# A change to a kernel

A Trainium2 kernel in raw Bass. Each change is traced through the code before it is run; then its result is given, and at the end why.

## The inputs

From the reference program:

~~~python
D_MODEL = 1024
BATCH = 1
SEQ = 256
DEPTH = 1
CHUNK = 64
RNN_WIDTH = 1024
RNN_BLOCKS = 16
RNN_BLOCK_DIM = RNN_WIDTH // RNN_BLOCKS
CONV_WIDTH = 4
LRU_C = 8.0
FOX_HEADS = 16
FOX_HEAD_DIM = 64
FOX_WIDTH = FOX_HEADS * FOX_HEAD_DIM
QUERY_BLOCK = 128
N_BRANCHES = 2
IN_COLS = 2 * RNN_WIDTH + 3 * FOX_WIDTH + FOX_HEADS + N_BRANCHES * D_MODEL
N_EXPERTS = 32
TOP_K = 4
D_FF = 1024
SWIGLU_LIMIT = 7.0
SWIGLU_ALPHA = 1.702
RMS_EPS = 1e-6
kernel_name = "hybrid_rglru_fox_moe_block"
_drawn_inputs = setup_inputs
def setup_inputs(seed: int = 0) -> dict:
    key = jax.random.key(seed)
    ks = jax.random.split(key, 24)
    f32 = jnp.float32
    nrm = lambda k, shape, scale: jax.random.normal(k, shape, f32) * scale
    u = jax.random.uniform(ks[9], (RNN_WIDTH,), f32, 0.9, 0.999)
    sig_l = u ** (1.0 / LRU_C)
    lru_lambda = jnp.log(sig_l) - jnp.log1p(-sig_l)
    return {
        "x": nrm(ks[0], (BATCH, SEQ, D_MODEL), 1.0),
        "g_mix": 1.0 + nrm(ks[1], (D_MODEL,), 0.02),
        "w_in": nrm(ks[2], (D_MODEL, IN_COLS), D_MODEL ** -0.5),
        "conv_w": nrm(ks[3], (CONV_WIDTH, RNN_WIDTH), CONV_WIDTH ** -0.5),
        "conv_b": nrm(ks[4], (RNN_WIDTH,), 0.01),
        "w_rg": nrm(ks[5], (RNN_BLOCKS, RNN_BLOCK_DIM, RNN_BLOCK_DIM), RNN_BLOCK_DIM ** -0.5),
        "b_rg": nrm(ks[6], (RNN_WIDTH,), 0.01),
        "w_ig": nrm(ks[7], (RNN_BLOCKS, RNN_BLOCK_DIM, RNN_BLOCK_DIM), RNN_BLOCK_DIM ** -0.5),
        "b_ig": nrm(ks[8], (RNN_WIDTH,), 0.01),
        "lru_lambda": lru_lambda,
        "b_f": 2.0 + nrm(ks[10], (FOX_HEADS,), 0.1),
        "w_lru_out": nrm(ks[11], (RNN_WIDTH, D_MODEL), RNN_WIDTH ** -0.5),
        "w_fox_out": nrm(ks[12], (FOX_WIDTH, D_MODEL), FOX_WIDTH ** -0.5),
        "w_o": nrm(ks[13], (D_MODEL, D_MODEL), D_MODEL ** -0.5),
        "g_ffn": 1.0 + nrm(ks[14], (D_MODEL,), 0.02),
        "w_router": nrm(ks[15], (D_MODEL, N_EXPERTS), D_MODEL ** -0.5),
        "b_router": nrm(ks[16], (N_EXPERTS,), 0.01),
        "w_gate_up": nrm(ks[17], (N_EXPERTS, D_MODEL, 2 * D_FF), D_MODEL ** -0.5),
        "b_gate_up": nrm(ks[18], (N_EXPERTS, 2 * D_FF), 0.01),
        "w_down": nrm(ks[19], (N_EXPERTS, D_FF, D_MODEL), D_FF ** -0.5),
        "b_down": nrm(ks[20], (N_EXPERTS, D_MODEL), 0.01),
        "g_final": 1.0 + nrm(ks[21], (D_MODEL,), 0.02),
    }
def setup_inputs(seed=0):
    import zlib
    import numpy as np
    out = dict(_drawn_inputs(seed))
    spreads = {}
    factors = {'b_rg': 26.616, 'b_ig': 25.74, 'b_gate_up': 8.0, 'b_down': 8.0, 'g_final': 20.972}
    for name, (base, spread) in spreads.items():
        noise = np.random.default_rng([zlib.crc32(name.encode()), seed]).standard_normal(out[name].shape)
        drawn = base * np.exp(spread * noise) if base else spread * noise
        out[name] = __import__('jax').numpy.asarray(drawn.astype(out[name].dtype))
    for name, factor in factors.items():
        out[name] = (out[name] * factor).astype(out[name].dtype)
    return out
~~~

## The kernel

This version passes the check below. Parts that the changes do not touch are left out, as marked.

~~~python
import math
from contextlib import ExitStack
import numpy as np
import concourse.bass as bass
from concourse import mybir
F32 = mybir.dt.float32
F32R = mybir.dt.float32r
I32 = mybir.dt.int32
ALU = mybir.AluOpType
ACT = mybir.ActivationFunctionType
AX = mybir.AxisListType
P = 128
S, D = 256, 1024
TT = S // P
KT = D // P
HEADS, HD = 16, 64
N_EXP, TOP_K, FF = 32, 4, 1024
CONV = 4
RMS_EPS = 1e-6
LRU_C = 8.0
LIMIT, ALPHA = 7.0, 1.702
MASKED = -1e30
BIG = 3.0e38
CC = 256
CHUNK = 2048
RING = 12
MIX_RING = 8
SLOTS = 64
ROUNDS = S // SLOTS
PAIRS = N_EXP // 2
GU_CHUNKS, DN_CHUNKS = KT, KT // 2
EXP_CHUNKS = GU_CHUNKS + DN_CHUNKS
assert EXP_CHUNKS == RING
C_LRU, C_K, C_Q, C_V, C_LG, C_GL, C_GF, C_WL, C_WF, C_WO = (4 * i for i in range(10))
MIX_CHUNKS = 40
W_IN_COL = {C_LRU: 0, C_K: 3072, C_Q: 2048, C_V: 4096, C_LG: 1024, C_GL: 5136, C_GF: 6160}
F_COL = 5120
assert MIX_CHUNKS % MIX_RING == 0
EXTRA = (0, 1, 2, 8, 9)
NVEC = 80
V_GMIX, V_CONVW, V_CONVB, V_BRG, V_BIG, V_LAM, V_GFFN = 0, 8, 40, 48, 56, 64, 72
def hybrid_block(nc, x, g_mix, w_in, conv_w, conv_b, w_rg, b_rg, w_ig, b_ig, lru_lambda, b_f,
# ... lines 43 to 45 left out
    with ctx:
        def sb(name, shape, dt=F32):
            return ctx.enter_context(nc.sbuf_tensor(name, shape, dt))
        def bank(name):
            return ctx.enter_context(nc.psum_tensor(name, [P, 512], F32))
        def sem(name):
            return ctx.enter_context(nc.semaphore(name))
        def alias(name, shape, dt, at):
            return nc.alloc_sbuf_tensor_at(name, shape, dt, offset=at)
        BUF = 4 * CHUNK
        PADDED = 4 * KT * (S + CONV - 1)
# ... lines 57 to 59 left out
        def take(n=BUF):
            at = where[0]
            where[0] += n
            return at
# ... lines 64 to 67 left out
        x_sb = alias("x_sb", [P, TT, D], F32, take())
# ... lines 69 to 74 left out
        XC = alias("XC", [P, KT, S], F32, xc_at)
        r_at, i_at = take(), take()
        R = alias("R", [P, KT, S], F32, r_at)
        I = alias("I", [P, KT, S], F32, i_at)
        y_hi = alias("y_hi", [P, KT, S], F32R, r_at)
        y_lo = alias("y_lo", [P, KT, S], F32R, i_at)
        LG = alias("LG", [P, KT, S], F32, take())
        q_at = take()
        Q = alias("Q", [P, KT, S], F32, q_at)
        k_at = take()
        K = alias("K", [P, KT, S], F32, k_at)
        v_at = take()
        V = alias("V", [P, TT, D], F32, v_at)
        gl_at = take()
        GL = alias("GL", [P, KT, S], F32, gl_at)
        GF = alias("GF", [P, KT, S], F32, lp_at)
        L = sb("L", [P, 2, 3 * P])
        PT = sb("PT", [P, 2, 3 * P])
        causal = sb("causal", [P, 3 * P])
        ident = sb("ident", [P, P])
        pick = sb("pick", [P, N_EXP + 2])
        rest_row = sb("rest_row", [P, 1])
        same_half = sb("same_half", [P, P])
        rows = sb("rows", [NVEC, P])
        vec = sb("vec", [P, NVEC])
        wf = sb("wf", [P, KT, HEADS])
        wr = sb("wr", [P, KT, N_EXP])
        neg8 = sb("neg8", [HEADS, HEADS])
        iota = sb("iota", [P, 2, SLOTS])
        stat = sb("stat", [P, 96])
        lam = sb("lam", [P, 5, KT])
        bf = sb("bf", [HEADS, 1])
        brt = sb("brt", [P, N_EXP])
        epsc = sb("epsc", [P, 1])
        flag = sb("flag", [1, 4])
        flag_i = sb("flag_i", [1, 1], I32)
        cumf = sb("cumf", [HEADS, S])
        def flat(t):
            return t[:, :, :].rearrange("p a b -> p (a b)")
        wrg_bd = flat(GL)[:, 0:1024].rearrange("p (j o) -> p j o", j=KT)
        wig_bd = flat(GL)[:, 1024:2048].rearrange("p (j o) -> p j o", j=KT)
        fz = flat(LG)[0:HEADS, 0:2048].rearrange("p (n s) -> p n s", n=8)
        hT32 = XC
        mult = flat(lru_pad)[:, 0:2048].rearrange("p (j s) -> p j s", j=KT)
        xs = flat(K).rearrange("p (t d) -> p t d", t=TT)
        a_sq = flat(GL)[:, 0:2048].rearrange("p (j s) -> p j s", j=KT)
        mg = XC
        tmp = GL[:, 0:2, :]
        h2 = alias("h2", [P, TT, D], F32, hh_at)
# ... lines 124 to 130 left out
        gffn_b = flat(LG)[:, 0:1024]
# ... lines 132 to 138 left out
        Y = mo[:, 512:1024]
# ... lines 140 to 146 left out
        EW = N_EXP + TOP_K
# ... lines 148 to 158 left out
        ps = [bank("s0"), bank("s1")]
        pt, po = bank("pt"), bank("po")
        ga, gb = bank("ga"), bank("gb")
        ob = [po, ga]
        acc = [[ps[0], ps[1]], [pt, po]]
        loaded = [sem(f"slot{i}_loaded") for i in range(RING)]
        extra_loaded = {c: sem(f"extra{c}_loaded") for c in EXTRA}
        x_loaded = [sem(f"x{t}_loaded") for t in range(TT)]
        rows_loaded, gatew_loaded, small_loaded, late_loaded, gfin_loaded = (
            sem(n) for n in ("rows_loaded", "gatew_loaded", "small_loaded", "late_loaded", "gfin_loaded"))
        ident_ready, pick_ready, causal_ready, neg8_ready, iota_ready, tri_ready, ones_ready, gatew_zeroed = (
            sem(n) for n in ("ident_ready", "pick_ready", "causal_ready", "neg8_ready", "iota_ready", "tri_ready", "ones_ready",
                             "gatew_zeroed"))
        gp_step, act_step, dve_step = sem("gp_step"), sem("act_step"), sem("dve_step")
        chunk_done = sem("chunk_done")
        hi_ready, lo_dve_ready, lo_pool_ready = sem("hi_ready"), sem("lo_dve_ready"), sem("lo_pool_ready")
        act_evac, dve_evac = sem("act_evac"), sem("dve_evac")
        hT32_ready, hT_hi_ready, hT_lo_ready = sem("hT32_ready"), sem("hT_hi_ready"), sem("hT_lo_ready")
# ... lines 177 to 186 left out
        f_psum, f_exp, cum_ready, s_psum, logits_ready, exp_ready, p_ready, pt_psum, pt_ready, o_psum, o_evac = (
            sem(n) for n in ("f_psum", "f_exp", "cum_ready", "s_psum", "logits_ready", "exp_ready", "p_ready", "pt_psum",
                             "pt_ready", "o_psum", "o_evac"))
        sumsq2, sumsq2_ready, rms2, rs2_ready, h2_scaled, bgu_part_ready, bgu_split, rest_row_ready, h2T_psum, h2T_ready, router_psum, neg_top, exp_top, mask_ready, pos_psum = (
            sem(n) for n in ("sumsq2", "sumsq2_ready", "rms2", "rs2_ready", "h2_scaled", "bgu_part_ready", "bgu_split", "rest_row_ready", "h2T_psum", "h2T_ready", "router_psum", "neg_top",
                             "exp_top", "mask_ready", "pos_psum"))
        h2_ready = [sem(f"h2_ready{t}") for t in range(TT)]
# ... lines 194 to 205 left out
        def mixer_chunk_src(c):
            g = c // 4 * 4
            if g in W_IN_COL:
                w, col = w_in, W_IN_COL[g] + (c - g) * CC
            else:
                w, col = {C_WL: w_lru_out, C_WF: w_fox_out, C_WO: w_o}[g], (c - g) * CC
            return w[:, col:col + CC].rearrange("(k p) n -> p k n", p=P)
        @block.sync
        def _(sp):
            for t in range(TT):
                sp.dma_start(x_sb[:, t, :], x[0, t * P:(t + 1) * P, :]).then_inc(x_loaded[t], 16)
            for src, r0 in ((g_mix, V_GMIX), (conv_b, V_CONVB), (b_rg, V_BRG), (b_ig, V_BIG), (lru_lambda, V_LAM), (g_ffn, V_GFFN)):
                sp.dma_start(rows[r0:r0 + KT, :], src.rearrange("(j p) -> j p", p=P)).then_inc(rows_loaded, 16)
            sp.dma_start(rows[8:40, :], conv_w.rearrange("w (j p) -> (w j) p", p=P)).then_inc(rows_loaded, 16)
            for c in range(MIX_CHUNKS):
                if c == 2:
                    sp.dma_start(wf[:, :, :], w_in[:, F_COL:F_COL + HEADS].rearrange("(k p) n -> p k n", p=P)).then_inc(small_loaded, 16)
                    sp.dma_start(bf[:, :], b_f.rearrange("(h a) -> h a", a=1)).then_inc(small_loaded, 16)
                    sp.dma_start(wr[:, :, :], w_router.rearrange("(k p) n -> p k n", p=P)).then_inc(small_loaded, 16)
                    sp.dma_start(brt[:, :], b_router.rearrange("(a n) -> a n", a=1).broadcast_to([P, N_EXP])).then_inc(small_loaded, 16)
                if c >= MIX_RING:
                    sp.wait_ge(lo_dve_ready, c - MIX_RING + 1)
                    sp.wait_ge(lo_pool_ready, c - MIX_RING + 1)
                sp.dma_start(ring[:, c % MIX_RING, :].rearrange("p (k n) -> p k n", k=KT),
                             mixer_chunk_src(c)).then_inc(loaded[c % MIX_RING], 16)
            def load_chunk(e, c, buf, loaded_sem):
                if c < GU_CHUNKS:
                    src = w_gate_up[bass.ds(e, 1), c * P:(c + 1) * P, :].rearrange("e p n -> p (e n)")
                else:
                    j = c - GU_CHUNKS
                    src = w_down[bass.ds(e, 1), 2 * j * P:2 * (j + 1) * P, :].rearrange("e (i p) n -> p (e i) n", p=P)
                    buf = buf.rearrange("p (i n) -> p i n", i=2)
                sp.dma_start(buf, src).then_inc(loaded_sem, 16)
            def ring_after_split(e, c):
                sp.wait_ge(lo_dve_ready, MIX_CHUNKS - MIX_RING + c + 1)
                sp.wait_ge(lo_pool_ready, MIX_CHUNKS - MIX_RING + c + 1)
                load_chunk(e, c, ring[:, c, :], loaded[c])
            def load_extra(c):
                load_chunk(0, c, extra[c][:, :], extra_loaded[c])
# ... lines 245 to 265 left out
            def load_expert(e, first, chunks=range(EXP_CHUNKS)):
                for c in chunks:
                    sp.wait_ge(chunk_done, first + (c - RING + 1))
                    load_chunk(e, c, ring[:, c, :], loaded[c])
# ... lines 270 to 284 left out
        def _(g):
            steps = [0]
            def link(ins):
                steps[0] += 1
                ins.then_inc(gp_step, 1)
                g.wait_ge(gp_step, steps[0])
# ... lines 291 to 300 left out
            for r0 in range(0, P, N_EXP):
# ... lines 302 to 305 left out
                else:
                    ins.then_inc(pick_ready, 1)
            link(g.memset(same_half[:, :], 0.0))
            for h in (0, SLOTS):
                g.memset(same_half[h:h + SLOTS, h:h + SLOTS], 1.0).then_inc(pick_ready, 1)
                g.wait_ge(pick_ready, 2 + h // SLOTS)
            link(g.memset(causal[:, :], 0.0))
            for k0 in (0, 2 * P):
                g.affine_select(out=causal[:, k0:k0 + P], in_=causal[:, k0:k0 + P], compare_op=ALU.is_ge, fill=MASKED,
                                base=0, pattern=[[-1, P]], channel_multiplier=1).then_inc(causal_ready, 1)
            link(g.memset(neg8[:, :], 0.0))
            g.affine_select(out=neg8[:, :], in_=neg8[:, :], compare_op=ALU.not_equal, fill=-math.sqrt(HD), base=0,
                            pattern=[[-1, HEADS]], channel_multiplier=1).then_inc(neg8_ready, 1)
            g.iota(iota[:, :, :], pattern=[[0, 2], [1, SLOTS]], base=0, channel_multiplier=0,
                   allow_small_or_imprecise_dtypes=True).then_inc(iota_ready, 1)
            def split_upper(c):
                g.wait_ge(hi_ready, c + 1)
                src = ring[:, c % MIX_RING, :].rearrange("p (k n) -> p k n", k=KT)
                g.tensor_tensor(w_lo[c % 2][:, KT // 2:, :], src[:, KT // 2:, :], w_hi[c % 2][:, KT // 2:, :].bitcast(F32),
                                ALU.subtract).then_inc(lo_pool_ready, 1)
            for c in range(30):
                split_upper(c)
            g.wait_ge(ylru_ready, 1)
            g.dma_start(gffn_b, g_ffn.rearrange("(a n) -> a n", a=1).broadcast_to([P, D])).then_inc(late_loaded, 16)
            g.dma_start(bdn, b_down[:, :]).then_inc(late_loaded, 16)
            g.wait_ge(o_hi_ready, 1)
            g.tensor_tensor(hT_lo[:, 0:6, :], Q[:, 0:6, :], hT_hi[:, 0:6, :].bitcast(F32), ALU.subtract).then_inc(o_lo_ready, 1)
            for c in range(30, 34):
                split_upper(c)
# ... lines 335 to 352 left out
        def _(act):
            steps = [0]
            def link(ins):
                steps[0] += 1
                ins.then_inc(act_step, 1)
                act.wait_ge(act_step, steps[0])
# ... lines 359 to 364 left out
            def evac(c):
                g, j = c // 4 * 4, c % 4
                act.wait_ge(chunk_done, c + 1)
                src = pj[c % 2][:, :].rearrange("p (a s) -> p a s", a=2)
                if g == C_V:
                    dst = V[:, :, j * CC:(j + 1) * CC]
                elif g == C_LRU:
                    dst = lru_pad[:, 2 * j:2 * j + 2, CONV - 1:]
                else:
                    dst = {C_K: K, C_Q: Q, C_LG: LG, C_GL: GL, C_GF: GF}[g][:, 2 * j:2 * j + 2, :]
                act.activation(dst, src, ACT.Identity).then_inc(act_evac, 1)
            def split(c):
                act.wait_ge(loaded[c % MIX_RING], 16 * (c // MIX_RING + 1))
                if c >= 2:
                    act.wait_ge(chunk_done, c - 1)
                act.activation(w_hi[c % 2][:, :, :], ring[:, c % MIX_RING, :].rearrange("p (k n) -> p k n", k=KT),
                               ACT.Identity).then_inc(hi_ready, 1)
            def after_chunk(c):
                if c + 2 < MIX_CHUNKS:
                    split(c + 2)
                if c < C_WL:
                    evac(c)
            split(0)
            for j in range(4):
                act.wait_ge(hT32_ready, 2 * j + 2)
                act.activation(hT_hi[:, 2 * j:2 * j + 2, :], hT32[:, 2 * j:2 * j + 2, :], ACT.Identity).then_inc(hT_hi_ready, 1)
            split(1)
            for c in range(4):
                after_chunk(c)
            act.wait_ge(f_psum, 1)
            act.wait_ge(small_loaded, 64)
            link(act.activation(fz[:, 0, :], ga[0:HEADS, 0:S], ACT.Identity, bias=bf[:, 0:1]))
            link(act.activation(fz[:, 1, :], fz[:, 0, :], ACT.Abs))
            act.activation(fz[:, 2, :], fz[:, 1, :], ACT.Exp, scale=-1.0).then_inc(f_exp, 1)
            act.wait_ge(lam_abs, 1)
            act.activation(lam[:, 1, :], lam[:, 0, :], ACT.Exp, scale=-1.0).then_inc(lam_exp, 1)
            for j in range(KT):
                after_chunk(C_K + j)
                act.wait_ge(gates_psum, j + 1)
                b = (ga, gb)[j % 2]
                act.activation(R[:, j, :], b[:, 0:S], ACT.Sigmoid, bias=vec[:, V_BRG + j:V_BRG + j + 1]).then_inc(ri_ready, 1)
                act.activation(I[:, j, :], b[:, S:2 * S], ACT.Sigmoid, bias=vec[:, V_BIG + j:V_BIG + j + 1]).then_inc(ri_ready, 1)
            act.wait_ge(loga_ready, KT)
            act.activation(mult, R[:, :, :], ACT.Tanh).then_inc(tanh_ready, 1)
# ... lines 409 to 476 left out
                def hg_copy(b):
                    act.wait_ge(gathered, b + 1)
                    act.activation(hg[:, 0:KT // 2, :, :], ga[:, :].rearrange("p (k i s) -> p k i s", i=2, s=SLOTS),
                                   ACT.Identity).then_inc(hg_ready, 1)
                def sigmoid_of(n):
                    act.wait_ge(gate_ready, n + 1)
                    act.activation(sig, gate, ACT.Sigmoid, scale=ALPHA).then_inc(sig_ready, 1)
                def moves_of(n):
                    act.wait_ge(act_transposed, n + 1)
                    act.activation(actT, ga[:, :].rearrange("p (j h s) -> p j h s", h=2, s=SLOTS), ACT.Identity).then_inc(actT_ready, 1)
                    act.wait_ge(chunk_done, n * EXP_CHUNKS + MIX_CHUNKS + EXP_CHUNKS)
                    act.activation(Y, gb[:, :], ACT.Identity).then_inc(y_ready, 1)
# ... lines 489 to 509 left out
            for t in range(TT):
# ... lines 511 to 515 left out
                act.activation(stat[:, 64 + t:65 + t], stat[:, 66 + t:67 + t], ACT.Sqrt, scale=1.0 / D,
                               bias=epsc[:, 0:1]).then_inc(rms3, 1)
        @block.vector
        def _(dve):
            v = nc.vector
            steps = [0]
            def link(ins):
                steps[0] += 1
                ins.then_inc(dve_step, 1)
                dve.wait_ge(dve_step, steps[0])
            v.memset(epsc[:, :], RMS_EPS).then_inc(eps_ready, 1)
            for i in range(4):
                v.memset(rest_row[i * N_EXP:(i + 1) * N_EXP, :], float(i % 2)).then_inc(rest_row_ready, 1)
            dve.wait_ge(x_loaded[1], 16)
            v.tensor_tensor_reduce(out=flat(XC)[:, 0:D], in0=x_sb[:, 1, :], in1=x_sb[:, 1, :], scale=1.0, scalar=0.0,
                                   op0=ALU.mult, op1=ALU.add, accum_out=stat[:, 1:2]).then_inc(sumsq_ready, 1)
            dve.wait_ge(rms_ready, 1)
            link(v.reciprocal(stat[:, 4:6], stat[:, 2:4]))
            for t in range(TT):
                v.tensor_scalar(xs[:, t, :], x_sb[:, t, :], stat[:, 4 + t:5 + t], None, ALU.mult).then_inc(xs_ready, 1)
            v.memset(lru_pad[:, :, 0:CONV - 1], 0.0).then_inc(pad_ready, 1)
            dve.wait_ge(vec_psum, 1)
            v.tensor_copy(vec[:, :], ga[:, 0:NVEC]).then_inc(vec_ready, 1)
            dve.wait_ge(vec_ready, 1)
            dve.wait_ge(sumsq_ready, TT)
            def split_lower(c):
                dve.wait_ge(hi_ready, c + 1)
                src = ring[:, c % MIX_RING, :].rearrange("p (k n) -> p k n", k=KT)
                v.tensor_tensor(w_lo[c % 2][:, 0:KT // 2, :], src[:, 0:KT // 2, :], w_hi[c % 2][:, 0:KT // 2, :].bitcast(F32),
                                ALU.subtract).then_inc(lo_dve_ready, 1)
            def hT_rest(j):
                dve.wait_ge(hT_hi_ready, j + 1)
                v.tensor_tensor(hT_lo[:, 2 * j:2 * j + 2, :], hT32[:, 2 * j:2 * j + 2, :],
                                hT_hi[:, 2 * j:2 * j + 2, :].bitcast(F32), ALU.subtract).then_inc(hT_lo_ready, 1)
            split_lower(0)
            for j in range(KT):
                dve.wait_ge(hT_psum, j // 2 + 1)
                v.tensor_scalar(hT32[:, j, :], (ps[0], ps[1], pt, po)[j // 2][:, S * (j % 2):S * (j % 2) + S],
                                vec[:, V_GMIX + j:V_GMIX + j + 1], None, ALU.mult).then_inc(hT32_ready, 1)
                if j in (3, 5, 7):
                    hT_rest(j // 2 - 1)
            hT_rest(3)
            split_lower(1)
            link(v.scalar_tensor_tensor(lam[:, 0, :], vec[:, V_LAM:V_LAM + KT], -1.0, vec[:, V_LAM:V_LAM + KT], ALU.mult, ALU.max))
            v.tensor_copy(lam[:, 1, :], lam[:, 0, :]).then_inc(lam_abs, 1)
            dve.wait_ge(small_loaded, 64)
            v.tensor_tensor(wr[:, :, :], wr[:, :, :], vec[:, V_GFFN:V_GFFN + KT].unsqueeze(2).broadcast_to([P, KT, N_EXP]),
                            ALU.mult).then_inc(wr_ready, 1)
            dve.wait_ge(pad_ready, 1)
            dve.wait_ge(f_psum, 1)
            for c in range(4):
                split_lower(c + 2)
# ... lines 568 to 585 left out
            def half_log1p(e, y, w, q):
                link(v.tensor_scalar(w, e, 2.0, None, ALU.add))
                link(v.reciprocal(w, w))
                link(v.tensor_tensor(y, e, w, ALU.mult))
                link(v.tensor_tensor(w, y, y, ALU.mult))
                link(v.tensor_scalar(q, w, 1.0 / 15.0, None, ALU.mult))
                for k in (13, 11, 9, 7, 5, 3):
                    link(v.scalar_tensor_tensor(q, q, 1.0 / k, w, ALU.add, ALU.mult))
                link(v.scalar_tensor_tensor(q, q, 1.0, y, ALU.add, ALU.mult))
# ... lines 595 to 599 left out
            dve.wait_ge(f_exp, 1)
            half_log1p(fz[:, 2, :], fz[:, 3, :], fz[:, 4, :], fz[:, 5, :])
            split_lower(7)
            link(v.tensor_scalar(fz[:, 3, :], fz[:, 0, :], 0.0, None, ALU.min))
            link(v.scalar_tensor_tensor(fz[:, 4, :], fz[:, 5, :], -2.0, fz[:, 3, :], ALU.mult, ALU.add))
            link(v.memset(fz[:, 6, :], 1.0))
            v.tensor_tensor_scan(cumf[:, :], fz[:, 6, :], fz[:, 4, :], 0.0, ALU.mult, ALU.add).then_inc(cum_ready, 1)
            for j in range(KT):
                if j >= 2:
                    split_lower(C_K + 2 + j)
                dve.wait_ge(ri_ready, 2 * j + 1)
                v.tensor_scalar(R[:, j, :], R[:, j, :], lam[:, 0, j:j + 1], None, ALU.mult).then_inc(loga_ready, 1)
            dve.wait_ge(cum_ready, 1)
            def merge_lru(c):
                dve.wait_ge(gl_ready, 1)
                dve.wait_ge(chunk_done, C_WL + c + 1)
                v.tensor_tensor(mg[:, 2 * c:2 * c + 2, :], pj[c % 2][:, :].rearrange("p (a s) -> p a s", a=2),
                                GL[:, 2 * c:2 * c + 2, :], ALU.mult).then_inc(dve_evac, 1)
# ... lines 618 to 679 left out
            for c in range(4):
# ... lines 681 to 688 left out
                v.tensor_tensor(y_lo[:, 2 * c:2 * c + 2, :], mg[:, 2 * c:2 * c + 2, :],
                                y_hi[:, 2 * c:2 * c + 2, :].bitcast(F32), ALU.subtract).then_inc(m_lo_ready, 1)
                split_lower(C_WF + c + 2)
            for c in range(4):
# ... lines 693 to 695 left out
                v.tensor_tensor(x_sb[:, :, c * CC:(c + 1) * CC], x_sb[:, :, c * CC:(c + 1) * CC],
                                pj[c % 2][:, :].rearrange("p (a s) -> p a s", a=2), ALU.add).then_inc(dve_evac, 1)
            link(v.memset(lg[:, :, 0:TOP_K], BIG))
            link(v.memset(comb[:, :, N_EXP:], 0.0))
            link(v.memset(pos[:, :, :], -1.0))
            dve.wait_ge(sumsq2, 8)
            v.tensor_reduce(stat[:, 20:22], stat[:, 48:56].rearrange("p (t c) -> p t c", t=TT), AX.X, ALU.add).then_inc(sumsq2_ready, 1)
            dve.wait_ge(rms2, 1)
            v.reciprocal(stat[:, 26:28], stat[:, 22:24]).then_inc(rs2_ready, 1)
            dve.wait_ge(rs2_ready, 1)
            dve.wait_ge(late_loaded, 96)
            v.scalar_tensor_tensor(h2[:, 1, :], x_sb[:, 1, :], stat[:, 27:28], gffn_b, ALU.mult, ALU.mult).then_inc(h2_ready[1], 1)
            dve.wait_ge(router_psum, 1)
            for t in range(TT):
                link(v.scalar_tensor_tensor(lg[:, t, TOP_K:], ga[:, t * N_EXP:(t + 1) * N_EXP], stat[:, 26 + t:27 + t],
                                            brt[:, :], ALU.mult, ALU.add))
            for t in range(TT):
                link(v.max(top8[:, t, :], lg[:, t, :]))
            v.tensor_scalar(stat[:, 30:32], top8[:, :, TOP_K], -1.0, None, ALU.mult).then_inc(neg_top, 1)
            for t in range(TT):
                link(v.match_replace(rep[:, t, :], top8[:, t, :], lg[:, t, :], -BIG))
            v.tensor_tensor(msk, rep[:, :, TOP_K:], lg[:, :, TOP_K:], ALU.not_equal).then_inc(mask_ready, 1)
            dve.wait_ge(mask_ready, 1)
            dve.wait_ge(pos_psum, 1)
            link(v.scalar_tensor_tensor(pos[:, :, 0:N_EXP], ga[:, 256:256 + TT * N_EXP].rearrange("p (t e) -> p t e", t=TT),
                                        1.0, msk, ALU.add, ALU.mult))
            link(v.tensor_scalar(pos[:, :, 0:N_EXP], pos[:, :, 0:N_EXP], -1.0, None, ALU.add))
            def combine_weights():
                dve.wait_ge(exp_top, TT)
                link(v.tensor_tensor(expw, expw, msk, ALU.mult))
                link(v.reduce_sum(stat[:, 32:34], expw, AX.X))
                link(v.reciprocal(stat[:, 34:36], stat[:, 32:34]))
                v.tensor_tensor(comb[:, :, 0:N_EXP], expw, stat[:, 34:36].unsqueeze(2).broadcast_to([P, TT, N_EXP]),
                                ALU.mult).then_inc(comb_ready, 1)
                dve.wait_ge(comb_ready, 1)
            def find_overflow():
                dve.wait_ge(maxT_psum, 1)
                link(v.reduce_max(flag[0:1, 0:1], po[0:1, 0:P], AX.X))
                link(v.tensor_scalar(flag[0:1, 1:2], flag[0:1, 0:1], float(SLOTS) - 0.5, None, ALU.is_gt))
                v.tensor_copy(flag_i[0:1, 0:1], flag[0:1, 1:2]).then_inc(flag_ready, 1)
            def build_sel(e):
                v.tensor_tensor(sel, iota[:, :, :].rearrange("p a s -> p (a s)").unsqueeze(1).unsqueeze(1).broadcast_to([P, TT, 2, P])
                                , pos[:, :, bass.ds(e, 2)].unsqueeze(3).broadcast_to([P, TT, 2, P]),
                                ALU.is_equal).then_inc(sel_ready, 1)
            def weigh_sel(e):
                v.tensor_tensor(selW, sel, comb[:, :, bass.ds(e, 2)].unsqueeze(3).broadcast_to([P, TT, 2, P]),
                                ALU.mult).then_inc(sel_ready, 1)
            def build_onehot(e):
                v.tensor_tensor(onehot[:, :, :], pick[:, bass.ds(e, 2)].unsqueeze(2).broadcast_to([P, 2, P]),
                                same_half[:, :].unsqueeze(1).broadcast_to([P, 2, P]), ALU.mult).then_inc(onehot_ready, 1)
# ... lines 746 to 748 left out
                def glu_of(n):
                    c0 = n * 2
                    dve.wait_ge(chunk_done, n * EXP_CHUNKS + MIX_CHUNKS + GU_CHUNKS)
                    v.tensor_scalar(gate, pj[0][:, :], LIMIT, None, ALU.min).then_inc(gate_ready, 1)
                    v.tensor_scalar(up, pj[1][:, :], LIMIT, -LIMIT, ALU.min, ALU.max).then_inc(moe_step, 1)
                    dve.wait_ge(gate_ready, n + 1)
                    dve.wait_ge(sig_ready, n + 1)
                    v.tensor_tensor(glu, gate, sig, ALU.mult).then_inc(moe_step, 1)
                    dve.wait_ge(moe_step, c0 + 2)
                    v.scalar_tensor_tensor(prod, up, 1.0, glu, ALU.add, ALU.mult).then_inc(act_ready, 1)
                def hg_copy(b):
                    dve.wait_ge(gathered, b + 1)
                    v.tensor_copy(hg[:, KT // 2:, :, :], gb[:, :].rearrange("p (k i s) -> p k i s", i=2, s=SLOTS)).then_inc(hg_ready, 1)
# ... lines 762 to 811 left out
        def _(pe):
# ... lines 813 to 824 left out
            def free_pj(c):
                if c - 2 >= C_WL:
                    pe.wait_ge(dve_evac, c - 1 - C_WL)
                elif c >= 2:
                    pe.wait_ge(act_evac, c - 1)
            def chunk(c):
                g = c // 4 * 4
                b = c % 2
                a_hi, a_lo = (y_hi, y_lo) if g in (C_WL, C_WO) else (hT_hi, hT_lo)
                pe.wait_ge(hi_ready, c + 1)
                pe.wait_ge(lo_dve_ready, c + 1)
                pe.wait_ge(lo_pool_ready, c + 1)
                free_pj(c)
                for a in range(2):
                    for k in range(KT):
                        if c == 0 and a == 0 and k % 2 == 0:
                            pe.wait_ge(hT_lo_ready, k // 2 + 1)
                        if c == C_WO and a == 0 and k % 2 == 0:
                            pe.wait_ge(m_hi_ready, k // 2 + 1)
                            pe.wait_ge(m_lo_ready, k // 2 + 1)
                        for n, (w, x_) in enumerate(((w_hi, a_hi), (w_hi, a_lo), (w_lo, a_hi))):
                            if g in (C_V, C_WO):
                                lhs, rhs = x_[:, k, a * P:(a + 1) * P], w[b][:, k, :]
                            else:
                                lhs, rhs = w[b][:, k, a * P:(a + 1) * P], x_[:, k, :]
                            last = mm(pj[b][:, a * S:(a + 1) * S], lhs, rhs, start=(k == 0 and n == 0),
                                      stop=(k == KT - 1 and n == 2))
                last.then_inc(chunk_done, 1)
            chunk(0)
            pe.wait_ge(hT32_ready, KT)
            pe.wait_ge(vec_ready, 1)
            pe.wait_ge(small_loaded, 64)
            for k in range(KT):
                last = mm(ga[0:HEADS, 0:S], wf[:, k, :], hT32[:, k, :], start=(k == 0), stop=(k == KT - 1))
            last.then_inc(f_psum, 1)
            for c in range(1, C_K):
                chunk(c)
            for j in range(KT):
                chunk(C_K + j)
                if j == 0:
# ... lines 865 to 871 left out
                mm(b[:, 0:S], wrg_bd[:, j, :], XC[:, j, :], start=True, stop=True)
                mm(b[:, S:2 * S], wig_bd[:, j, :], XC[:, j, :], start=True, stop=True).then_inc(gates_psum, 1)
            for s in range(HEADS + 2):
                if s < HEADS:
                    if s == 0:
                        pe.wait_ge(cum_ready, 1)
                        pe.wait_ge(neg8_ready, 1)
                    if s % 4 == 0:
                        pe.wait_ge(act_evac, C_Q + s // 4 + 1)
                    if s >= 2:
                        pe.wait_ge(logits_ready, s - 1)
                    j, r0 = s // 2, HD * (s % 2)
                    for q, (c0, n) in enumerate(((0, P), (P, 2 * P))):
                        mm(ps[s % 2][:, c0:c0 + n], Q[r0:r0 + HD, j, q * P:(q + 1) * P], K[r0:r0 + HD, j, 0:n],
                           start=True, stop=False)
                        last = mm(ps[s % 2][:, c0:c0 + n], neg8[:, s:s + 1].broadcast_to([HEADS, P]), cumf[:, 0:n],
                                  start=False, stop=True)
                    last.then_inc(s_psum, 1)
                if C_V + s == C_WL:
                    pe.wait_ge(y_hi_ready, 1)
                    pe.wait_ge(y_lo_ready, 1)
                chunk(C_V + s)
                if 1 <= s <= HEADS:
# ... lines 895 to 897 left out
                    for b in range(3):
                        last = nc.tensor.transpose(pt[:, b * P:(b + 1) * P], L[:, (s - 1) % 2, b * P:(b + 1) * P], ident[:, :])
                    last.then_inc(pt_psum, 1)
                if s >= 2:
                    h = s - 2
# ... lines 903 to 921 left out
            def x2_transpose(c):
                pe.wait_ge(dve_evac, C_WO - C_WL + c + 1)
                for j in range(2):
                    for t in range(TT):
                        last = nc.tensor.transpose(acc[c // 2][c % 2][:, j * S + t * P:j * S + (t + 1) * P],
                                                   x_sb[:, t, (2 * c + j) * P:(2 * c + j + 1) * P], ident[:, :])
                last.then_inc(h2T_psum, 1)
            def route(c, t):
                for k in (2 * c, 2 * c + 1):
                    last = mm(ga[:, t * N_EXP:(t + 1) * N_EXP], h2T[:, k, t * P:(t + 1) * P], wr[:, k, :], start=(k == 0),
                              stop=(k == KT - 1))
                return last
# ... lines 934 to 949 left out
            def transpose_combine():
                pe.wait_ge(comb_ready, 1)
                for t in range(TT):
                    last = nc.tensor.transpose(pt[0:N_EXP, t * P:(t + 1) * P], comb[:, t, 0:N_EXP], ident[:, :])
                last.then_inc(combT_psum, 1)
                pe.wait_ge(maxp_ready, 1)
                nc.tensor.transpose(po[0:1, 0:P], stat[:, 36:37], ident[:, :]).then_inc(maxT_psum, 1)
            def open_sums():
                pe.wait_ge(combT_ready, 1)
                pe.wait_ge(flag_ready, 1)
                for t in range(TT):
                    for h in range(2):
                        mm(acc[t][h][:, :], combT[:, t * P:(t + 1) * P], bdn[:, h * 512:(h + 1) * 512], start=True, stop=True,
                           skip_group_check=True)
            def expert_round(b0, n0, t0, first=False):
                def gather():
                    for k in range(KT):
                        for t in range(TT):
                            last = mm((ga, gb)[k // 4][:, k % 4 * P:(k % 4 + 1) * P], h2[:, t, k * P:(k + 1) * P],
                                      sel[:, t, :, 0:SLOTS], start=(t == 0), stop=(t == TT - 1))
                    last.then_inc(gathered, 1)
                def chunk_here(n, c, peeled):
                    if peeled and c in EXTRA:
                        pe.wait_ge(extra_loaded[c], 16)
                        return extra[c]
                    uses = MIX_CHUNKS // MIX_RING if c < MIX_RING else 0
                    pe.wait_ge(loaded[c], n * 16 + 16 * (uses + (c not in EXTRA)))
                    return ring[:, c, :]
                def gate_up(n, i, peeled=False):
                    for b in range(2):
                        mm(pj[b][:, :], onehot[:, i, :], bgu[:, b * 512:(b + 1) * 512], start=True, stop=False)
                    for c in range(GU_CHUNKS):
                        w = chunk_here(n, c, peeled)
                        for q in range(4):
                            h = SLOTS * (q % 2)
                            last = mm(pj[q // 2][h:h + SLOTS, :], hg[:, c, i, :], w[:, q * 512:(q + 1) * 512],
                                      start=False, stop=(c == GU_CHUNKS - 1))
                        last.then_inc(chunk_done, 1)
                def down(n, peeled=False):
                    pe.wait_ge(act_ready, n + 1)
                    for j in range(4):
                        last = nc.tensor.transpose(ga[:, j * P:(j + 1) * P], prod[:, j * P:(j + 1) * P], ident[:, :])
                    last.then_inc(act_transposed, 1)
                    pe.wait_ge(actT_ready, n + 1)
                    for c in range(DN_CHUNKS):
                        w = chunk_here(n, GU_CHUNKS + c, peeled)
                        for a in range(2):
                            f = 2 * c + a
                            for q in range(2):
                                h = SLOTS * q
                                last = mm(gb[h:h + SLOTS, :], actT[:, f % 4, f // 4, :],
                                          w[:, a * D + q * 512:a * D + (q + 1) * 512], start=(f == 0), stop=(f == KT - 1))
                        last.then_inc(chunk_done, 1)
                def scatter(n, i):
                    pe.wait_ge(y_ready, n + 1)
                    for t in range(TT):
                        for q in range(2):
                            h = SLOTS * q
                            last = mm(acc[t][q][:, :], selWT[h:h + SLOTS, i, t * P:(t + 1) * P], Y[h:h + SLOTS, :],
                                      start=False, stop=True, skip_group_check=True)
                        last.then_inc(scattered, 1)
                pe.wait_ge(sel_ready, b0 * 2 + 1)
                if first:
                    for t in range(TT):
                        pe.wait_ge(h2_ready[t], 1)
                gather()
                if first:
                    transpose_combine()
                    pe.wait_ge(bgu_split, 1)
                def pair(p, peeled=False):
                    n, b = p * 2 + n0, p + b0
                    pe.wait_ge(hg_ready, b * 2 + 2)
                    pe.wait_ge(onehot_ready, b + 1)
                    gate_up(n, 0, peeled)
                    if peeled:
                        open_sums()
                    pe.wait_ge(sel_ready, b * 2 + 2)
                    for i in range(2):
                        for t in range(TT):
                            last = nc.tensor.transpose(gb[:, (i * TT + t) * P:(i * TT + t + 1) * P], selW[:, t, i, :], ident[:, :])
                    last.then_inc(selw_transposed, 1)
                    pe.wait_ge(selwt_ready, p + t0 + 1)
                    down(n, peeled)
                    scatter(n, 0)
                    gate_up(n + 1, 1)
                    pe.wait_ge(sel_ready, b * 2 + 3)
                    gather()
                    pe.wait_ge(hg_ready, b * 2 + 4)
# ... lines 1038 to 1049 left out
_INS = ["x", "g_mix", "w_in", "conv_w", "conv_b", "w_rg", "b_rg", "w_ig", "b_ig", "lru_lambda", "b_f", "w_lru_out",
        "w_fox_out", "w_o", "g_ffn", "w_router", "b_router", "w_gate_up", "b_gate_up", "w_down", "b_down", "g_final"]
def kernel(**inputs):
# ... lines 1053 to 1056 left out
    for name in _INS:
        a = np.ascontiguousarray(inputs[name])
        arrays[f"in_{name}"] = a
        args.append(nc.dram_tensor(f"in_{name}", a.shape, mybir.dt.from_np(a.dtype), kind="ExternalInput").ap())
    out = nc.dram_tensor("out_0", inputs["x"].shape, F32, kind="ExternalOutput").ap()
# ... lines 1062 to 1065 left out
~~~

## The check

Each version is built for the chip and then run in the instruction-level simulator with its race detector on. The run must end, and the outputs must be finite and agree with the reference within bounds. A version can fail by a data race, a semaphore race, a deadlock, NaN or inf, wrong values, a read of memory that it has not written, or a refusal by the build. The simulator fills memory that was never written with NaN and refuses most reads of bytes that still belong to an earlier tile.

## Change 1, to the kernel above

~~~diff
--- before.py
+++ after.py
@@ -14,6 +14,7 @@
 TT = S // P
 KT = D // P
 HEADS, HD = 16, 64
+F_REST, F_ROWS = 32, 48
 N_EXP, TOP_K, FF = 32, 4, 1024
 CONV = 4
 RMS_EPS = 1e-6
@@ -78,7 +79,8 @@
         I = alias("I", [P, KT, S], F32, i_at)
         y_hi = alias("y_hi", [P, KT, S], F32R, r_at)
         y_lo = alias("y_lo", [P, KT, S], F32R, i_at)
-        LG = alias("LG", [P, KT, S], F32, take())
+        lg_at = take()
+        LG = alias("LG", [P, KT, S], F32, lg_at)
         q_at = take()
         Q = alias("Q", [P, KT, S], F32, q_at)
         k_at = take()
@@ -97,23 +99,26 @@
         same_half = sb("same_half", [P, P])
         rows = sb("rows", [NVEC, P])
         vec = sb("vec", [P, NVEC])
-        wf = sb("wf", [P, KT, HEADS])
+        wf = sb("wf", [P, KT, F_ROWS])
         wr = sb("wr", [P, KT, N_EXP])
-        neg8 = sb("neg8", [HEADS, HEADS])
+        neg8 = sb("neg8", [F_ROWS, HEADS])
+        neg8_r = sb("neg8_r", [F_ROWS, HEADS], F32R)
         iota = sb("iota", [P, 2, SLOTS])
         stat = sb("stat", [P, 96])
         lam = sb("lam", [P, 5, KT])
-        bf = sb("bf", [HEADS, 1])
+        bf = sb("bf", [F_ROWS, 1])
         brt = sb("brt", [P, N_EXP])
         epsc = sb("epsc", [P, 1])
         flag = sb("flag", [1, 4])
         flag_i = sb("flag_i", [1, 1], I32)
-        cumf = sb("cumf", [HEADS, S])
+        cumf_r = sb("cumf_r", [F_ROWS, S], F32R)
         def flat(t):
             return t[:, :, :].rearrange("p a b -> p (a b)")
         wrg_bd = flat(GL)[:, 0:1024].rearrange("p (j o) -> p j o", j=KT)
         wig_bd = flat(GL)[:, 1024:2048].rearrange("p (j o) -> p j o", j=KT)
-        fz = flat(LG)[0:HEADS, 0:2048].rearrange("p (n s) -> p n s", n=8)
+        fz = flat(LG)[0:F_ROWS, 0:2048].rearrange("p (n s) -> p n s", n=8)
+        cumf = fz[:, 7, :]
+        cumf_part = alias("cumf_part", [F_ROWS, S], F32R, lg_at + 5 * 4 * S)
         hT32 = XC
         mult = flat(lru_pad)[:, 0:2048].rearrange("p (j s) -> p j s", j=KT)
         xs = flat(K).rearrange("p (t d) -> p t d", t=TT)
@@ -166,8 +171,8 @@
         x_loaded = [sem(f"x{t}_loaded") for t in range(TT)]
         rows_loaded, gatew_loaded, small_loaded, late_loaded, gfin_loaded = (
             sem(n) for n in ("rows_loaded", "gatew_loaded", "small_loaded", "late_loaded", "gfin_loaded"))
-        ident_ready, pick_ready, causal_ready, neg8_ready, iota_ready, tri_ready, ones_ready, gatew_zeroed = (
-            sem(n) for n in ("ident_ready", "pick_ready", "causal_ready", "neg8_ready", "iota_ready", "tri_ready", "ones_ready",
+        ident_ready, pick_ready, causal_ready, neg8_ready, iota_ready, f_zeroed, tri_ready, ones_ready, gatew_zeroed = (
+            sem(n) for n in ("ident_ready", "pick_ready", "causal_ready", "neg8_ready", "iota_ready", "f_zeroed", "tri_ready", "ones_ready",
                              "gatew_zeroed"))
         gp_step, act_step, dve_step = sem("gp_step"), sem("act_step"), sem("dve_step")
         chunk_done = sem("chunk_done")
@@ -219,8 +224,10 @@
             sp.dma_start(rows[8:40, :], conv_w.rearrange("w (j p) -> (w j) p", p=P)).then_inc(rows_loaded, 16)
             for c in range(MIX_CHUNKS):
                 if c == 2:
-                    sp.dma_start(wf[:, :, :], w_in[:, F_COL:F_COL + HEADS].rearrange("(k p) n -> p k n", p=P)).then_inc(small_loaded, 16)
-                    sp.dma_start(bf[:, :], b_f.rearrange("(h a) -> h a", a=1)).then_inc(small_loaded, 16)
+                    sp.wait_ge(f_zeroed, 2)
+                    for r0 in (0, F_REST):
+                        sp.dma_start(wf[:, :, r0:r0 + HEADS], w_in[:, F_COL:F_COL + HEADS].rearrange("(k p) n -> p k n", p=P)).then_inc(small_loaded, 16)
+                        sp.dma_start(bf[r0:r0 + HEADS, :], b_f.rearrange("(h a) -> h a", a=1)).then_inc(small_loaded, 16)
                     sp.dma_start(wr[:, :, :], w_router.rearrange("(k p) n -> p k n", p=P)).then_inc(small_loaded, 16)
                     sp.dma_start(brt[:, :], b_router.rearrange("(a n) -> a n", a=1).broadcast_to([P, N_EXP])).then_inc(small_loaded, 16)
                 if c >= MIX_RING:
@@ -314,7 +321,9 @@
                 g.affine_select(out=causal[:, k0:k0 + P], in_=causal[:, k0:k0 + P], compare_op=ALU.is_ge, fill=MASKED,
                                 base=0, pattern=[[-1, P]], channel_multiplier=1).then_inc(causal_ready, 1)
             link(g.memset(neg8[:, :], 0.0))
-            g.affine_select(out=neg8[:, :], in_=neg8[:, :], compare_op=ALU.not_equal, fill=-math.sqrt(HD), base=0,
+            link(g.affine_select(out=neg8[:, :], in_=neg8[:, :], compare_op=ALU.not_equal, fill=-math.sqrt(HD), base=0,
+                                 pattern=[[-1, HEADS]], channel_multiplier=1))
+            g.affine_select(out=neg8[:, :], in_=neg8[:, :], compare_op=ALU.not_equal, fill=-math.sqrt(HD), base=-F_REST,
                             pattern=[[-1, HEADS]], channel_multiplier=1).then_inc(neg8_ready, 1)
             g.iota(iota[:, :, :], pattern=[[0, 2], [1, SLOTS]], base=0, channel_multiplier=0,
                    allow_small_or_imprecise_dtypes=True).then_inc(iota_ready, 1)
@@ -392,8 +401,8 @@
             for c in range(4):
                 after_chunk(c)
             act.wait_ge(f_psum, 1)
-            act.wait_ge(small_loaded, 64)
-            link(act.activation(fz[:, 0, :], ga[0:HEADS, 0:S], ACT.Identity, bias=bf[:, 0:1]))
+            act.wait_ge(small_loaded, 96)
+            link(act.activation(fz[:, 0, :], ga[0:F_ROWS, 0:S], ACT.Identity, bias=bf[:, 0:1]))
             link(act.activation(fz[:, 1, :], fz[:, 0, :], ACT.Abs))
             act.activation(fz[:, 2, :], fz[:, 1, :], ACT.Exp, scale=-1.0).then_inc(f_exp, 1)
             act.wait_ge(lam_abs, 1)
@@ -524,8 +533,11 @@
                 ins.then_inc(dve_step, 1)
                 dve.wait_ge(dve_step, steps[0])
             v.memset(epsc[:, :], RMS_EPS).then_inc(eps_ready, 1)
+            v.memset(wf[:, :, HEADS:F_REST], 0.0).then_inc(f_zeroed, 1)
+            v.memset(bf[:, :], 0.0).then_inc(f_zeroed, 1)
             for i in range(4):
                 v.memset(rest_row[i * N_EXP:(i + 1) * N_EXP, :], float(i % 2)).then_inc(rest_row_ready, 1)
+            dve.wait_ge(rest_row_ready, 4)
             dve.wait_ge(x_loaded[1], 16)
             v.tensor_tensor_reduce(out=flat(XC)[:, 0:D], in0=x_sb[:, 1, :], in1=x_sb[:, 1, :], scale=1.0, scalar=0.0,
                                    op0=ALU.mult, op1=ALU.add, accum_out=stat[:, 1:2]).then_inc(sumsq_ready, 1)
@@ -558,7 +570,7 @@
             split_lower(1)
             link(v.scalar_tensor_tensor(lam[:, 0, :], vec[:, V_LAM:V_LAM + KT], -1.0, vec[:, V_LAM:V_LAM + KT], ALU.mult, ALU.max))
             v.tensor_copy(lam[:, 1, :], lam[:, 0, :]).then_inc(lam_abs, 1)
-            dve.wait_ge(small_loaded, 64)
+            dve.wait_ge(small_loaded, 96)
             v.tensor_tensor(wr[:, :, :], wr[:, :, :], vec[:, V_GFFN:V_GFFN + KT].unsqueeze(2).broadcast_to([P, KT, N_EXP]),
                             ALU.mult).then_inc(wr_ready, 1)
             dve.wait_ge(pad_ready, 1)
@@ -603,7 +615,11 @@
             link(v.tensor_scalar(fz[:, 3, :], fz[:, 0, :], 0.0, None, ALU.min))
             link(v.scalar_tensor_tensor(fz[:, 4, :], fz[:, 5, :], -2.0, fz[:, 3, :], ALU.mult, ALU.add))
             link(v.memset(fz[:, 6, :], 1.0))
-            v.tensor_tensor_scan(cumf[:, :], fz[:, 6, :], fz[:, 4, :], 0.0, ALU.mult, ALU.add).then_inc(cum_ready, 1)
+            link(v.tensor_tensor_scan(cumf, fz[:, 6, :], fz[:, 4, :], 0.0, ALU.mult, ALU.add))
+            link(v.tensor_scalar(cumf_part[:, :], cumf, rest_row[0:F_ROWS, 0:1], None, ALU.mult))
+            dve.wait_ge(neg8_ready, 1)
+            link(v.tensor_copy(neg8_r[:, :], neg8[:, :]))
+            v.tensor_tensor(cumf_r[:, :], cumf, cumf_part[:, :].bitcast(F32), ALU.subtract).then_inc(cum_ready, 1)
             for j in range(KT):
                 if j >= 2:
                     split_lower(C_K + 2 + j)
@@ -703,8 +719,6 @@
             dve.wait_ge(rms2, 1)
             v.reciprocal(stat[:, 26:28], stat[:, 22:24]).then_inc(rs2_ready, 1)
             dve.wait_ge(rs2_ready, 1)
-            dve.wait_ge(late_loaded, 96)
-            v.scalar_tensor_tensor(h2[:, 1, :], x_sb[:, 1, :], stat[:, 27:28], gffn_b, ALU.mult, ALU.mult).then_inc(h2_ready[1], 1)
             dve.wait_ge(router_psum, 1)
             for t in range(TT):
                 link(v.scalar_tensor_tensor(lg[:, t, TOP_K:], ga[:, t * N_EXP:(t + 1) * N_EXP], stat[:, 26 + t:27 + t],
@@ -716,6 +730,8 @@
                 link(v.match_replace(rep[:, t, :], top8[:, t, :], lg[:, t, :], -BIG))
             v.tensor_tensor(msk, rep[:, :, TOP_K:], lg[:, :, TOP_K:], ALU.not_equal).then_inc(mask_ready, 1)
             dve.wait_ge(mask_ready, 1)
+            dve.wait_ge(late_loaded, 96)
+            v.scalar_tensor_tensor(h2[:, 1, :], x_sb[:, 1, :], stat[:, 27:28], gffn_b, ALU.mult, ALU.mult).then_inc(h2_ready[1], 1)
             dve.wait_ge(pos_psum, 1)
             link(v.scalar_tensor_tensor(pos[:, :, 0:N_EXP], ga[:, 256:256 + TT * N_EXP].rearrange("p (t e) -> p t e", t=TT),
                                         1.0, msk, ALU.add, ALU.mult))
@@ -853,9 +869,9 @@
             chunk(0)
             pe.wait_ge(hT32_ready, KT)
             pe.wait_ge(vec_ready, 1)
-            pe.wait_ge(small_loaded, 64)
+            pe.wait_ge(small_loaded, 96)
             for k in range(KT):
-                last = mm(ga[0:HEADS, 0:S], wf[:, k, :], hT32[:, k, :], start=(k == 0), stop=(k == KT - 1))
+                last = mm(ga[0:F_ROWS, 0:S], wf[:, k, :], hT32[:, k, :], start=(k == 0), stop=(k == KT - 1))
             last.then_inc(f_psum, 1)
             for c in range(1, C_K):
                 chunk(c)
@@ -875,7 +891,6 @@
                 if s < HEADS:
                     if s == 0:
                         pe.wait_ge(cum_ready, 1)
-                        pe.wait_ge(neg8_ready, 1)
                     if s % 4 == 0:
                         pe.wait_ge(act_evac, C_Q + s // 4 + 1)
                     if s >= 2:
@@ -884,7 +899,7 @@
                     for q, (c0, n) in enumerate(((0, P), (P, 2 * P))):
                         mm(ps[s % 2][:, c0:c0 + n], Q[r0:r0 + HD, j, q * P:(q + 1) * P], K[r0:r0 + HD, j, 0:n],
                            start=True, stop=False)
-                        last = mm(ps[s % 2][:, c0:c0 + n], neg8[:, s:s + 1].broadcast_to([HEADS, P]), cumf[:, 0:n],
+                        last = mm(ps[s % 2][:, c0:c0 + n], neg8_r[:, s:s + 1].broadcast_to([F_ROWS, P]), cumf_r[:, 0:n],
                                   start=False, stop=True)
                     last.then_inc(s_psum, 1)
                 if C_V + s == C_WL:
@@ -1021,13 +1036,13 @@
                     pe.wait_ge(hg_ready, b * 2 + 2)
                     pe.wait_ge(onehot_ready, b + 1)
                     gate_up(n, 0, peeled)
-                    if peeled:
-                        open_sums()
                     pe.wait_ge(sel_ready, b * 2 + 2)
                     for i in range(2):
                         for t in range(TT):
                             last = nc.tensor.transpose(gb[:, (i * TT + t) * P:(i * TT + t + 1) * P], selW[:, t, i, :], ident[:, :])
                     last.then_inc(selw_transposed, 1)
+                    if peeled:
+                        open_sums()
                     pe.wait_ge(selwt_ready, p + t0 + 1)
                     down(n, peeled)
                     scatter(n, 0)
~~~

### Trace

1. Inventory, in diff order.
- `F_REST, F_ROWS = 32, 48`: new constants.
- `lg_at` names the offset of `LG`.
- `wf` becomes [128, 8, 48], `neg8` [48, 16], `bf` [48, 1]. `neg8_r` [48, 16] F32R is new, and `cumf_r` [48, 256] F32R replaces the `cumf` allocation. `fz` covers 48 rows, `cumf` is `fz[:, 7, :]`, and `cumf_part` is an F32R alias at `lg_at + 5*4*S`.
- Semaphore `f_zeroed` is added.
- SP waits `f_zeroed` 2, then loads `wf` and `bf` twice. `small_loaded` waits go from 64 to 96.
- Pool adds a second `affine_select` on `neg8`.
- ACT reads `ga[0:48, 0:256]`.
- DVE zeroes part of `wf` and all of `bf`, and waits `rest_row_ready` 4. The cumulative sum is followed by a high/low split. The `h2[:, 1, :]` product moves after `mask_ready`.
- PE: the f matmul has 48 outputs. The decay matmul uses `neg8_r` and `cumf_r`, its `neg8_ready` wait is removed, and `open_sums()` moves after the `selW` transposes.

2. Layout and growth. `wf` goes from 512 to 1536 bytes per partition, `neg8_r` adds 64, and `cumf_r` replaces `cumf` at 1024. Growth is about 1.1 KiB. The allocation total cannot be formed because allocation lines are left out. `cumf_part` starts 5120 bytes into `LG`, and `fz[:, 5, :]` starts at 5*256*4 = 5120, so it occupies exactly slot 5. `cumf` at slot 7 ends at byte 8192, the end of `LG`.

3. Are all 48 columns of `wf` and rows of `bf` written before use? `v.memset(wf[:, :, HEADS:F_REST], 0.0)` writes columns 16..31, and the DMAs write 0..15 and 32..47. `bf` is zeroed whole, then rows 0..15 and 32..47 are loaded. The `bf` overwrite is ordered by `sp.wait_ge(f_zeroed, 2)`, which needs both memsets. They sit at the head of the DVE stream, before any wait on a load, so SP cannot be stuck there. The DMAs number 2+2+1+1 = 6, and 6*16 = 96, the full count in all three printed waits. A full count means every transfer has landed. PE waits for 96 before reading `wf`, and the memset of columns 16..31 precedes that through SP.

4. The f matmul. `wf[:, k, :]` is [128, 48], `hT32[:, k, :]` is [128, 256], and the output `ga[0:48, 0:256]` is 1 KiB of a bank. The preceding `ga` user is the `vec` transpose, whose reader raises `vec_ready`, which PE awaits. `start` at k=0 covers quadrants 0 and 1. Rows 16..31 come out 0. ACT reads all 48 rows after `f_psum`, and rows 16..31 go through Abs, Exp and `half_log1p` with finite values. Rows 32..47 equal rows 0..15.

5. `neg8`. The first select fills where p - j = 0, giving rows 0..15. The second has base -32, so p - j - 32 = 0 gives rows 32..47. Could the second Pool instruction overtake the first on other cores' partitions? `link(...)` puts a wait on `gp_step` between them, and the memset is linked too. `neg8_ready` rises only at the second. The DVE awaits it before `v.tensor_copy(neg8_r[:, :], neg8[:, :])`.

6. The split itself. `rest_row` takes `float(i % 2)`: rows 0..31 hold 0, rows 32..63 hold 1. `cumf_part` is therefore 0 in rows 0..31 and cumf rounded to F32R in rows 32..47. `cumf_r` is the rounded cumf in rows 0..31 and the remainder in rows 32..47. With -8 at both s and 32+s, the product sums high and remainder. The value -8 is exact, so precision returns nearly to fp32. Is a row pair ever mismatched? Rows 32..47 come from the same weights, bias and operations as rows 0..15.

7. Same-engine hazards there. The Trainium skill says the Vector engine's drain does not make a read-after-write safe without a semaphore. The scan, the `cumf_part` product and the `neg8_r` copy are each inside `link`, and `rest_row` is covered by `dve.wait_ge(rest_row_ready, 4)`. Slot 5 is overwritten only after the linked op that read `fz[:, 5, :]`. All operands start at partition 0, so the quadrant hang condition does not arise.

8. PE no longer waits `neg8_ready`. Does it see `neg8_r`? DVE issues the last subtract only after the copy's `dve_step` wait, and that subtract raises `cum_ready`, awaited at s == 0. Both matmul operands are F32R tensors written as F32R by DVE: stationary [48, 128] broadcast, moving [48, 128] or [48, 256]. Output stays within 384 columns of one bank. It adds to an fp32 Q·K product whose `start=True` set the same columns' bits; the operand formats differ, but accumulation in PSUM is fp32. The F32R stationary with step 0 is new; the Trainium skill does not say it is forbidden.

9. Is `LG` overwritten while `cumf` lives there? The ACT evacuation of chunks 16..19 needs `chunk_done` 17. PE reaches chunk 16 at s = 4, after the s = 0 `cum_ready` wait, when the last read of `cumf` is complete. `cumf_r` is separate memory, so heads 0..15 read it safely while `LG` changes. The later `gffn_b` load lies after `ylru_ready`.

10. `h2[:, 1, :]` moved. Does anything before it need it? PE's `route` reads `h2T` from `x2_transpose`, not `h2`; printed `h2_ready` waits are in the first `gather`. The DVE's `mask_ready` comes from its own work plus `router_psum`. The position matmuls are in lines left out, but they yield `pos_psum` from the mask, and `gather` comes later. `late_loaded` 96 still precedes `h2_ready[1]`, so PE's read of `bdn` in `open_sums` remains ordered. Whether `rep` or `msk` shares bytes with `gffn_b` or `h2` rests on alias lines left out.

11. `open_sums` moved. It writes `acc`, the banks `ps[0]`, `ps[1]`, `pt`, `po`; the `selW` transposes write `gb`, so their order does not matter for PSUM. Could a cycle form? The transposes await `sel_ready` 2, from `weigh_sel`, which needs `comb`; `combT_psum` and `maxT_psum` were raised by `transpose_combine` before `pair`. Nothing printed waits on an increment from `open_sums`; it has none. It still waits `combT_ready` and `flag_ready` before overwriting `pt` and `po`. `scatter(n, 0)` with `start=False` follows `down`, so the banks are opened with `start=True` first. The `selwt_ready` wait merely overlaps `open_sums`.

12. Weighing. No printed line gives a failure. The riskiest new access is the PE read of `neg8_r` and `cumf_r`, closed by the linked copy before the subtract that raises `cum_ready`. The residual risks are the hidden aliases around the moved `h2` product and the builder's view of the broadcast F32R stationary. The forecast is a pass.

Verdict before the run: it passes the check (chance of passing: 83 in 100).

### Result

The version failed with a data race.

~~~text
PsumBankConflict: PSUM bank conflict (core 0): PE WRITE(s1) and the earlier PE WRITE(s1) both use PSUM bank 3, partitions 0-31, and nothing orders them: the earlier instruction is PE instruction #670 and engine PE is only synchronized with PE instructions through #565. PSUM collision: two Tensor Engine matmuls from different row tiles (stationary operands at SBUF partitions 64 and 0, tiling mode 64x128) write the same PSUM bank quadrant (partitions 0-127 and 0-127) without ordering. The PE array runs different row tiles of one tiling mode concurrently; on trn2 this is NRT error 1004 (PSUM_COLLISION) at 4 or more fp32 columns per matmul and silently wrong sums at 1-2 columns.
Prior Instruction I-2814 :  PE Matmult out=[dt.float32@s1_set:[[512, 128], [1, 128]]] in=[dt.float32@K_65_set+131072:[[2048, 64], [1, 128]], dt.float32@Q_64_set+131072:[[2048, 64], [1, 128]]] start_tensor_calc=True stop_tensor_calc=False tile_size=(64, 128) tile_position=(64, 0) 
Current Instruction I-2815 :  PE Matmult out=[dt.float32@s1_set:[[512, 128], [1, 128]]] in=[dt.float32r@cumf_r_set:[[256, 48], [1, 128]], dt.float32r@neg8_r_set+1:[[16, 48], [0, 128]]] start_tensor_calc=False stop_tensor_calc=True tile_size=(64, 128) tile_position=(0, 0) 
~~~

## Trying a fix

The message names two PE writes to bank s1. I-2814 is the Q·K matmul of an odd head: `r0` is 64, so its stationary takes 64 partitions in row tile (64, 0) of mode 64x128. I-2815 is the decay matmul. Its contraction grew from 16 to 48 rows when change 1 replaced `neg8` and `cumf` by `neg8_r` and `cumf_r`, so it runs as 64x128 at (0, 0). Both share one mode but not one row tile, and queue order does not separate them. Sixteen rows use a smaller tile mode. The next block's Q·K meets the decay matmul again. The repair must leave mode 64x128. Padding to all 128 partitions, with zero weights and finite sums, does so; widening `F_ROWS` would also enlarge `wf` in unknown space.

~~~diff
--- before.py
+++ after.py
@@ -102,6 +102,6 @@
         wf = sb("wf", [P, KT, F_ROWS])
         wr = sb("wr", [P, KT, N_EXP])
-        neg8 = sb("neg8", [F_ROWS, HEADS])
-        neg8_r = sb("neg8_r", [F_ROWS, HEADS], F32R)
+        neg8 = sb("neg8", [P, HEADS])
+        neg8_r = sb("neg8_r", [P, HEADS], F32R)
         iota = sb("iota", [P, 2, SLOTS])
         stat = sb("stat", [P, 96])
@@ -112,5 +112,5 @@
         flag = sb("flag", [1, 4])
         flag_i = sb("flag_i", [1, 1], I32)
-        cumf_r = sb("cumf_r", [F_ROWS, S], F32R)
+        cumf_r = sb("cumf_r", [P, S], F32R)
         def flat(t):
             return t[:, :, :].rearrange("p a b -> p (a b)")
@@ -620,5 +620,6 @@
             dve.wait_ge(neg8_ready, 1)
             link(v.tensor_copy(neg8_r[:, :], neg8[:, :]))
-            v.tensor_tensor(cumf_r[:, :], cumf, cumf_part[:, :].bitcast(F32), ALU.subtract).then_inc(cum_ready, 1)
+            link(v.tensor_scalar(cumf_r[:, :], x_sb[:, 1, 0:S], 0.0, None, ALU.mult))
+            v.tensor_tensor(cumf_r[0:F_ROWS, :], cumf, cumf_part[:, :].bitcast(F32), ALU.subtract).then_inc(cum_ready, 1)
             for j in range(KT):
                 if j >= 2:
@@ -900,5 +901,5 @@
                         mm(ps[s % 2][:, c0:c0 + n], Q[r0:r0 + HD, j, q * P:(q + 1) * P], K[r0:r0 + HD, j, 0:n],
                            start=True, stop=False)
-                        last = mm(ps[s % 2][:, c0:c0 + n], neg8_r[:, s:s + 1].broadcast_to([F_ROWS, P]), cumf_r[:, 0:n],
+                        last = mm(ps[s % 2][:, c0:c0 + n], neg8_r[:, s:s + 1].broadcast_to([P, P]), cumf_r[:, 0:n],
                                   start=False, stop=True)
                     last.then_inc(s_psum, 1)
~~~

A contraction of 128 partitions uses the whole array, so the decay matmul is no second row tile of the 64x128 mode. `neg8` is zeroed on all rows before its fills, and `cumf_r` gets finite zeros, linked before the subtract. Both writes precede `cum_ready`. Bytes per partition do not grow, since the allocator reserves all partitions. The copy from `x_sb` reads data behind `x_loaded[1]`. The remaining risk is a later fault hidden by this one, likely around the moved `h2` product. Chance of passing: 84 in 100.

The patched version passed the check.

The run confirms that the collision on `s1` is gone and that the rest of the change passes, the moved `h2` product included; the patched version was not run on a chip. The patch cures the fault: a contraction over all `P` rows spans every row group. The try says that the repair must leave mode 64x128, which is too strict: a semaphore wait that orders the two PE writes would remove the collision as well. What the try calls a copy from `x_sb` is a product with 0.0, which writes zeros because `x_sb` is finite. The patch adds no wait on PE and takes back no part of the change. It costs one linked DVE operation that clears `cumf_r`. No other printed place needs the same mend.

## Why change 1 failed

The rule comes from the Trainium skill's PSUM page: TensorE writes from different row tiles of one tiling mode into one bank and quadrant collide unless they are ordered. Before the change, the 16 contraction rows of `neg8` gave, by inference, a 32-row tile, which is a different mode from that of the `Q`/`K` product. A chip would be harmed: the page measured the collision error at four or more fp32 columns, and each matmul here writes 128 or 256.

The trace in hindsight. Step 8 went wrong. It reached the very matmul, noted "stationary [48, 128] broadcast", and closed on "Output stays within 384 columns of one bank" and on fp32 accumulation. It took for granted that two matmuls in a row on TensorE into one bank need no further ordering, and did not ask which row tile each occupies.

The printed code allowed that question: `r0 = HD * (s % 2)` sets the start row of `Q` and `K`, and `F_ROWS` sets the rows of the decay matmul.

Step 12 repeated the error by ranking the linked copy before `cum_ready` as what closes this access. That covers the DVE writes to the operands, not the two PE writes to the bank. The numbers that decide steps 2, 3 and 9 hold: about 1.1 KiB of growth and 5120 for `cumf_part`, 96 for `small_loaded`, and chunk 16 at `s` = 4.

To carry over. When a change alters the contraction rows or the start partition of a matmul that writes a bank which another matmul also writes, work out both row-tile sizes and start partitions. Different row tiles of one tiling mode that write one bank and quadrant can collide, even on the one engine, unless something stronger than queue order, such as a semaphore wait, orders them.
